# A change to a kernel

A Trainium2 kernel in raw Bass. Each change is traced through the code before it is run; then its result is given, and at the end why.

## The inputs

From the reference program:

~~~python
D_MODEL = 1024
BATCH = 1
SEQ = 1024
DEPTH = 1
MEM_LEN = 256
EPS = 1e-6
D_MIX = D_MODEL
D_CONV = D_MIX // 2
CONV_HEADS = 8
CONV_WIDTH = 31
D_SSM = D_MIX - D_CONV
SSM_GROUP = 16
N_SSM_GROUPS = D_SSM // SSM_GROUP
SSM_STATE = 64
N_XHEADS = 4
XHEAD_DIM = D_MODEL // N_XHEADS
N_EXPERT_GROUPS = 4
EXPERTS_PER_GROUP = 8
N_EXPERTS = N_EXPERT_GROUPS * EXPERTS_PER_GROUP
TOP_K = 2
D_EXPERT = D_MODEL // 2
MOE_BLOCK = 128
kernel_name = "hymba_conformer_s5_hmoe_block"
~~~

The reference program's inputs, by name, type and shape:

~~~text
x: float32 [1, 1024, 1024]
mem: float32 [1, 256, 1024]
norm_mix_w: float32 [1, 1024]
w_in: float32 [1, 1024, 1536]
conv_w: float32 [1, 31, 512]
conv_b: float32 [1, 512]
conv_ln_w: float32 [1, 512]
conv_ln_b: float32 [1, 512]
ssm_A_re: float32 [1, 32, 64]
ssm_A_im: float32 [1, 32, 64]
ssm_log_dt: float32 [1, 32]
ssm_B_re: float32 [1, 32, 64, 16]
ssm_B_im: float32 [1, 32, 64, 16]
ssm_C_re: float32 [1, 32, 16, 64]
ssm_C_im: float32 [1, 32, 16, 64]
ssm_D: float32 [1, 32, 16]
ssm_glu_w: float32 [1, 32, 16, 32]
w_out: float32 [1, 1024, 1024]
norm_x_w: float32 [1, 1024]
norm_mem_w: float32 [1, 1024]
xq_w: float32 [1, 1024, 1024]
xk_w: float32 [1, 1024, 1024]
xv_w: float32 [1, 1024, 1024]
xo_w: float32 [1, 1024, 1024]
norm_ffn_w: float32 [1, 1024]
router_group_w: float32 [1, 1024, 4]
router_group_b: float32 [1, 4]
router_expert_w: float32 [1, 1024, 32]
router_expert_b: float32 [1, 4, 8]
moe_w1: float32 [1, 32, 1024, 512]
moe_w3: float32 [1, 32, 1024, 512]
moe_w2: float32 [1, 32, 512, 1024]
final_norm_w: float32 [1024]
~~~

## The kernel

This version passes the check below. Parts that the changes do not touch are left out, as marked.

~~~python
from contextlib import ExitStack
import numpy as np
import concourse.bass as bass
from concourse import mybir
F32 = mybir.dt.float32
F32R = mybir.dt.float32r
I32 = mybir.dt.int32
ALU = mybir.AluOpType
ACT = mybir.ActivationFunctionType
AX = mybir.AxisListType
P = 128
KB = 1024
# ... lines 13 to 22 left out
def hymba_layer(nc, x, mem, norm_mix_w, w_in, conv_w, conv_b, conv_ln_w, conv_ln_b,
# ... lines 24 to 27 left out
    _, S, D = x.shape
    M = mem.shape[1]
    TAPS, DC = conv_w.shape[1:]
    G, NS, CH = B_re.shape[1:]
    NG = router_group_w.shape[2]
    NE = router_expert_w.shape[2]
    EPG = NE // NG
    F = moe_w1.shape[3]
    EPS = 1e-6
    NT = S // P
    KD = D // P
    KC = DC // P
# ... lines 40 to 42 left out
    HD = D // NH
# ... lines 44 to 46 left out
    Q4 = KC
    GQ = P // CH
    PQ = GQ // 2
# ... lines 50 to 56 stand in the diff
    xn_rows = nc.dram_tensor("xn_rows", (S, D), F32, kind="Internal").ap()
    y_rows = nc.dram_tensor("y_rows", (2 * S, D), F32, kind="Internal").ap()
    base = (nc.sbuf_base + 63) // 64 * 64
    def sb(name, kb, shape, dt=F32):
        return nc.alloc_sbuf_tensor_at(name, shape, dt, offset=base + int(kb * KB))
    slab = [sb(f"slab{i}", 16 * i, [P, KD, BANK]) for i in range(3)]
    h = sb("h", 48, [P, NT, D])
# ... lines 64 to 70 left out
    mem_rows = sb("mem_rows", 68, [P, MT, D])
    xT = sb("xT", 80, [P, KD, S])
# ... lines 73 to 76 left out
    conv_acc = yT[:, KC:KD, :]
    c_raw = sb("c_raw", 112, [CH, 2, G * NS])
    PAD = TAPS - 1
    conv_in = sb("conv_in", 128, [P, KC, S + PAD])
    squares = sb("squares", 128, [P, 2, KC, BANK])
    u_perm = sb("u_perm", 144.5, [P, Q4, T, NC])
    b_raw = sb("b_raw", 144.5, [P, 2, NP, CH])
    rows_raw = sb("rows_raw", 146.5, [P, P])
# ... lines 85 to 91 stand in the diff
    phase = [sb("phase0", 172.5, [P, 2, PQ, NC]), sb("phase1", 44, [P, 2, PQ, NC])]
    bpow = sb("bpow", 176.5, [P, 2, PQ, P])
    kern = sb("kern", 180.5, [P, GQ, CH])
# ... lines 95 to 100 left out
    at = [195.25]
    def small(name, shape, dt=F32):
        n = int(np.prod(shape[1:])) * 4
        t = sb(name, at[0], shape, dt)
        at[0] += (n + 31) // 32 * 32 / KB
        assert base + at[0] * KB <= nc.sbuf_usable_end, (name, at[0])
# ... lines 107 to 109 left out
    par = small("par", [P, 5 * KD + 4 * KC])
# ... lines 111 to 117 left out
    stat = small("stat", [P, 3, NT])
# ... lines 119 to 132 left out
    xs = [sb("xs0", 40, [P, D]), sb("xs1", 88, [P, D])]
# ... lines 134 to 146 left out
    at[0] = 160.5
    def late(name, shape, dt=F32):
        n = int(np.prod(shape[1:])) * 4
        t = sb(name, at[0], shape, dt)
        at[0] += (n + 31) // 32 * 32 / KB
        assert at[0] <= 195.25, name
# ... lines 153 to 155 left out
    iota_n = late("iota_n", [P, P])
    assign_no = late("assign_no", [P, 2, NT])
# ... lines 158 to 166 left out
    rank = late("rank", [P, NT, NE])
    over = late("over", [P, NE, 7])
# ... lines 169 to 176 stand in the diff
    assert at[0] <= 188
    at[0] = 192
    gates = late("gates", [P, NT, 2])
    rows_of_block = late("rows_of_block", [P, 2, NB], I32)
    meta = late("meta", [P, MAXOV + 1], I32)
    gidx = [late(f"gidx{i}", [P, 1], I32) for i in range(2)]
    sidx = [late(f"sidx{i}", [P, 1], I32) for i in range(2)]
    fin_w = sb("fin_w", 203.25, [P, D])
    NRAW, NSPLIT = 6, 4
    HALF = KD // 2
    raw = [sb(f"raw{i}", 8 * i, [P, HALF, F]) for i in range(NRAW)]
    SPLIT_AT = (128, 144, 96, 112)
    w_hi = [sb(f"w_hi{i}", at_kb, [P, HALF, F], F32R) for i, at_kb in enumerate(SPLIT_AT)]
    w_lo = [sb(f"w_lo{i}", at_kb + 8, [P, HALF, F], F32R) for i, at_kb in enumerate(SPLIT_AT)]
    xg = [sb(f"xg{i}", 80 + 4 * i, [P, D]) for i in range(2)]
# ... lines 192 to 196 left out
    hid_hi = sb("hid_hi", 180, [P, KF, P], F32R)
    hid_lo = sb("hid_lo", 182, [P, KF, P], F32R)
# ... lines 199 to 206 stand in the diff
    bank_full = [sem(f"bank_full{i}") for i in range(8)]
    bank_free = [sem(f"bank_free{i}") for i in range(8)]
    bank_uses = [0] * 8
    use_of = {}
    consts_ready = sem("consts_ready")
    pool_step = sem("pool_step")
# ... lines 213 to 218 stand in the diff
    x_in = [sem(f"x_in{t}") for t in range(NT)]
    mem_in = sem("mem_in")
# ... lines 221 to 267 left out
    xn_out = [sem("xn_out0"), sem("xn_out1")]
# ... lines 269 to 273 left out
    sel_ready = sem("sel_ready")
    sel_used = sem("sel_used")
    class Norm:
        def __init__(self, name, *more):
            self.squares, self.var, self.root, self.rstd = (
                sem(f"{name}_{x}") for x in ("squares", "var", "root", "rstd"))
            if "scaled" in more:
                self.scaled = sem(f"{name}_scaled")
            if "stored" in more:
                self.stored = sem(f"{name}_stored")
    nx, nf = (Norm(n, "scaled", "stored") for n in ("nx", "nf"))
    nm, n1 = (Norm(n, "scaled") for n in ("nm", "n1"))
    n2 = Norm("n2")
    raw_in = [sem(f"raw_in{i}") for i in range(6)]
    hi_ready = sem("hi_ready")
    lo_ready = sem("lo_ready")
    piece_used = sem("piece_used")
    xg_in = [sem("xg_in0"), sem("xg_in1")]
    y_sent = [sem("y_sent0"), sem("y_sent1")]
    gidx_ready = sem("gidx_ready")
    sidx_ready = sem("sidx_ready")
    xg_turned = sem("xg_turned")
# ... lines 296 to 306 left out
    xg_clear = sem("xg_clear")
    rows_moved = sem("rows_moved")
    y_in = [sem(f"y_in{i}") for i in range(NY)]
    comb = sem("comb")
    out_ready = sem("out_ready")
    out_stored = [sem("out_stored0"), sem("out_stored1")]
    def full(eng, key):
        b, n = use_of[key]
        eng.wait_ge(bank_full[b], n)
        return bank[b]
    def wait_for(eng, s, n):
        if not (isinstance(n, int) and n <= 0):
            eng.wait_ge(s, n)
    def linker(eng, step):
        count = [0]
        def link(ins):
            count[0] += 1
            ins.then_inc(step, 1)
            eng.wait_ge(step, count[0])
# ... lines 326 to 328 left out
    slabs = [(w_in[0], 0, 0, None), (w_in[0], BANK, 1, None), (w_in[0], 2 * BANK, 2, None),
             (xk_w[0], 0, 0, ("g", KC - 1, 1)), (xk_w[0], BANK, 1, ("g", KC - 1, 1)),
# ... lines 331 to 340 left out
    with nc.Block() as block:
        @block.tensor
        def _(pe):
            def take(*banks):
                for b in banks:
                    if bank_uses[b]:
                        pe.wait_ge(bank_free[b], bank_uses[b])
            def give(b, ins, key):
                bank_uses[b] += 1
                use_of[key] = (b, bank_uses[b])
                ins.then_inc(bank_full[b], 1)
# ... lines 352 to 358 stand in the diff
                pe.wait_ge(norm.scaled, t + 1)
                take(*banks)
                for c in range(KD):
                    last = turn(bank[banks[c // 4]][:, (c % 4) * P:(c % 4 + 1) * P], src[:, c * P:(c + 1) * P])
                    if c == 3:
                        give(banks[0], last, (key, t, 0))
                bank_uses[banks[1]] += 1
# ... lines 366 to 372 stand in the diff
            give(2, last, "a_raw")
            pe.wait_ge(late_params_in, 16 * 3)
            for ri in range(2):
                for p in range(NP):
# ... lines 377 to 387 stand in the diff
                            last = nc.tensor.matmul(bank[b][:], slab[w][:, k, i * P:(i + 1) * P],
                                                    xT[:, k, half * BANK:(half + 1) * BANK],
# ... lines 390 to 392 left out
            for i in range(KC):
                for half in range(2):
                    b = 4 + half
                    take(b)
                    for k in range(KD):
                        last = nc.tensor.matmul(bank[b][:], slab[2][:, k, i * P:(i + 1) * P],
                                                xT[:, k, half * BANK:(half + 1) * BANK],
                                                start=(k == 0), stop=(k == KD - 1))
                    give(b, last, ("u", i, half))
            for t in range(MT):
                turn_rows(nm, mem_rows[:, t, :], t, (6, 7), "m")
            def setup(q):
# ... lines 405 to 410 left out
                for g2 in range(2):
                    take(g2)
                    rows = slice(g2 * NS, (g2 + 1) * NS)
# ... lines 414 to 439 left out
            def chunk_outputs(q):
# ... lines 441 to 444 left out
                for p in PAIRS:
# ... lines 446 to 448 left out
                    for ri in range(2):
                        for g2 in range(2):
                            rows = slice(g2 * NS, (g2 + 1) * NS)
# ... lines 452 to 479 left out
            def channel_means(src, ready, key):
                for half in range(2):
                    pe.wait_ge(ready, half + 1 if ready is not conv_done else KC)
# ... lines 483 to 525 left out
            pe.wait_ge(yconv_ready, KC)
# ... lines 527 to 556 left out
            for s in range(NT + 2):
# ... lines 558 to 588 left out
                if 0 <= t:
                    pe.wait_ge(nf.stored, t + 1)
# ... lines 591 to 609 left out
            give(1, nc.tensor.matmul(bank[1][:, 0:NT * NE], ones[:], mask, start=True, stop=True), "total")
            take(2)
            pe.wait_ge(sel_ready, 1)
# ... lines 613 to 615 left out
            last.then_inc(sel_used, 1)
            bank_uses[2] += 1
            take(*range(8))
            def turn_tokens(b, n, i):
                pe.wait_ge(xg_in[b], 16 * n)
# ... lines 621 to 623 left out
                last.then_inc(xg_turned, 1)
            def piece_ready(j, k):
                pe.wait_ge(hi_ready, 12 * j + k + 1)
                pe.wait_ge(lo_ready, 12 * j + k + 1)
                return w_hi[k % NSPLIT], w_lo[k % NSPLIT]
            def up(j, k, b, out, half):
# ... lines 630 to 634 left out
                last.then_inc(piece_used, 1)
# ... lines 636 to 640 left out
            def down(j, k, i):
# ... lines 642 to 644 left out
                for part in range(2):
# ... lines 646 to 653 left out
                    last.then_inc(piece_used, 1)
# ... lines 655 to 666 left out
            def next_block(j, s, final=False):
                i, b, k = 2 * j + 1 + s, 1 - s, 4 + 6 * s
                tokens_ready(i)
                up(j, k, b, bank[2][:], 0)
                turn_hidden(i - 1)
                up(j, k + 1, b, bank[2][:], 1)
                down(j, k + 2, i - 1)
                if not final:
                    turn_tokens(s, j + 2, i + 1)
                up(j, k + 4, b, bank[3][:], 0)
                up(j, k + 5, b, bank[3][:], 1)
# ... lines 678 to 682 left out
            for s in range(2):
                next_block(0, s)
            with pe.Fori(1, NE // 2 - 1) as j:
                for s in range(2):
                    next_block(j, s)
            next_block(NE // 2 - 1, 0, final=True)
            last_down(NE // 2 - 1)
            further = pe.value_load(meta[0:1, MAXOV:MAXOV + 1], min_val=0, max_val=MAXOV)
            with pe.Fori(0, MAXOV // 2) as o:
                with pe.If(2 * o < further):
                    turn_tokens(0, NE // 2 + o + 1, NE + 2 * o)
                    first_block(NE // 2 + o)
                    next_block(NE // 2 + o, 0, final=True)
                    last_down(NE // 2 + o)
        @block.sync
        def _(sp):
            def load_slab(n):
                w, c0, place, after = slabs[n]
                if after:
# ... lines 702 to 713 stand in the diff
            load_slab(3)
            load_slab(4)
# ... lines 716 to 740 left out
            for t in range(NT):
                sp.dma_start(h[:, t, :], x_rows[t]).then_inc(x_in[t], 16)
# ... lines 743 to 753 left out
            def load_half(j, k, weights, e, half):
                for part in (hi_ready, lo_ready):
                    wait_for(sp, part, 12 * j + k - NRAW + 1)
                n = HALF * F
                sp.dma_start(raw[k % NRAW][:].rearrange("p c f -> p (c f)"),
                             weights[bass.ds(e, 1)].rearrange("o (p c) f -> p (o c f)", p=P)
                             [:, half * n:(half + 1) * n]).then_inc(raw_in[k % NRAW], 16)
            def load_first(j, e):
                for k, (w, half) in enumerate(((w1, 0), (w1, 1), (w3, 0), (w3, 1))):
                    load_half(j, k, w, e, half)
            def load_next(j, s, e, before):
                for k, (w, n, half) in enumerate(((w1, e, 0), (w1, e, 1), (w2, before, 0), (w2, before, 1),
# ... lines 766 to 770 left out
            for half in range(2):
                full(sp, ("h2", NT - 1, half))
            load_first(0, 0)
            full(sp, ("h2T", NT - 2, 1))
            sp.wait_ge(xn_out[0], 16 * NT // 2)
            for s in range(2):
                load_next(0, s, 1 + s, s)
            with sp.Fori(1, NE // 2 - 1) as j:
                for s in range(2):
# ... lines 780 to 787 stand in the diff
                    e0, e1 = (sp.value_load(meta[0:1, bass.ds(2 * o + b, 1)], min_val=0, max_val=NE - 1)
                              for b in range(2))
# ... lines 790 to 792 left out
            sp.dma_start(fin_w[:], final_norm_w.partition_broadcast(P)).then_inc(final_w_in, 16)
# ... lines 794 to 800 left out
        def _(pool):
            link = linker(pool, pool_step)
            link(nc.gpsimd.memset(ident[:], 0.0))
# ... lines 804 to 812 stand in the diff
            for g in range(GQ):
                for e in range(2):
# ... lines 815 to 817 left out
            pool.wait_ge(nx.squares, NT)
            nc.gpsimd.memset(conv_in[:, :, 0:PAD], 0.0).then_inc(v_ready, 1)
            pool.wait_ge(nx.scaled, NT)
# ... lines 821 to 852 left out
            def tables(q):
# ... lines 854 to 887 left out
                for k in range(7):
                    w = 1 << k
                    power_up([e[:, ri, :, w:2 * w] for ri in range(2)], [e[:, ri, :, 0:w] for ri in range(2)],
                             [ph[:, ri, k, ps].unsqueeze(2).to_broadcast([P, PQ, w]) for ri in range(2)],
                             False, (PQ, w), phase_ready if k == 6 else None, q + 1)
            for i in range(KC):
                gated(i, 0)
                gated(i, 1)
                if i == 1:
# ... lines 897 to 905 stand in the diff
            nc.gpsimd.memset(ones[:], 1.0).then_inc(route_consts, 1)
            iota = dict(allow_small_or_imprecise_dtypes=True)
            nc.gpsimd.iota(iota_n[:], pattern=[[1, P]], base=0, channel_multiplier=0, **iota).then_inc(route_consts, 1)
# ... lines 909 to 914 stand in the diff
                    .then_inc(lo_ready, 1)
            last_token = pool.to_reg(S - 1)
            last_row = pool.to_reg(2 * S - 1)
            def fetch(b):
                pool.sem_inc(rows_moved, 1)
                nc.gpsimd.indirect_dma_start(
                    out=xg[b][:], out_offset=None, in_=xn_rows,
                    in_offset=bass.IndirectOffsetOnAxis(ap=gidx[b][:, 0:1], axis=0),
                    bounds_check=last_token, oob_is_err=False).then_inc(xg_in[b], 16)
            def send(b, i):
                pool.wait_ge(sidx_ready, i + 1)
                pool.wait_ge(yb_ready, i + 1)
                pool.sem_inc(rows_moved, 1)
                nc.gpsimd.indirect_dma_start(
# ... lines 929 to 938 stand in the diff
            for i in (2, 3):
# ... lines 940 to 991 stand in the diff
                nc.scalar.activation(scratch, src, ACT.Square, accum_out=st[:, 0, t:t + 1])\
                    .then_inc(norm.squares, 1)
# ... lines 994 to 996 left out
            def act_scale(norm, dst, src, t, st):
                act.wait_ge(norm.rstd, t + 1)
                nc.scalar.activation(dst, src, ACT.Copy, scale=st[:, 2, t:t + 1]).then_inc(norm.scaled, 1)
            act.wait_ge(x_in[0], 16)
            act_squares(nx, h[:, 0, :], 0, junk_x[:], stat)
            for t in range(NT):
                if t + 1 < NT:
                    act.wait_ge(x_in[t + 1], 16)
                    act_squares(nx, h[:, t + 1, :], t + 1, junk_x[:], stat)
                act_root(nx, t, stat)
# ... lines 1007 to 1010 left out
            act.wait_ge(nx.scaled, NT)
# ... lines 1012 to 1015 left out
            for i in range(KC):
                for half in range(2):
# ... lines 1018 to 1021 left out
                    nc.scalar.activation(conv_a[:], src[:], ACT.Copy).then_inc(conv_a_ready, 1)
                    act.wait_ge(conv_a_ready, n + 1)
                    nc.scalar.sem_inc(bank_free[half], 1)
# ... lines 1025 to 1027 left out
                    nc.scalar.sem_inc(bank_free[2 + half], 1)
            for q in range(NQ):
                for half in range(2):
                    src = full(act, ("u", q, half))
                    nc.scalar.activation(u_perm[:, q, :, half * NC // 2:(half + 1) * NC // 2],
                                         src[:].rearrange("p (c j) -> p j c", j=T), ACT.Copy).then_inc(u_ready, 1)
                    act.wait_ge(u_ready, 2 * q + half + 1)
                    nc.scalar.sem_inc(bank_free[4 + half], 1)
            for t in range(MT):
                for c in range(KD):
                    src = full(act, ("m", t, c // 4))
                    nc.scalar.activation(memT[:, c, t * P:(t + 1) * P], src[:, (c % 4) * P:(c % 4 + 1) * P], ACT.Copy,
                                         scale=par[:, 16 + c:17 + c]).then_inc(memT_ready, 1)
                    if c % 4 == 3:
                        act.wait_ge(memT_ready, t * KD + c + 1)
                        nc.scalar.sem_inc(bank_free[6 + c // 4], 1)
            def read_out(key, dst, src, ready, count, **how):
                b, _ = use_of[key]
                full(act, key)
                nc.scalar.activation(dst, src(bank[b]), how.pop("func", ACT.Copy), **how).then_inc(ready, 1)
                act.wait_ge(ready, count)
                nc.scalar.sem_inc(bank_free[b], 1)
# ... lines 1050 to 1115 left out
            def high_part(key, dst, ready, **how):
                src = full(act, key)
                nc.scalar.activation(dst, src[:], ACT.Copy, **how).then_inc(ready, 1)
# ... lines 1119 to 1141 left out
            for s in range(NT + 2):
                if s < NT:
# ... lines 1144 to 1146 left out
                    for hd in range(NH):
# ... lines 1148 to 1150 left out
                        if hd % 2:
                            act.wait_ge(exp_done, NH * s + hd + 1)
                            nc.scalar.sem_inc(bank_free[hd // 2], 1)
                if s + 1 < NT:
                    turned_high("h1T", s + 1, hT_hi, hT_hi_ready)
                if s + 2 < NT:
                    act_scale(n1, x1s[:], h[:, s + 2, :], s + 2, stat)
                t = s - 1
                if 0 <= t < NT:
# ... lines 1160 to 1162 left out
                    act_squares(nf, h[:, t, :], t, junk[:], stat)
                    act_root(nf, t, stat)
                    if t >= 2:
                        full(act, ("h2T", t - 2, 1))
                        act.wait_ge(xn_out[t % 2], 16 * (t // 2))
                    act_scale(nf, xs[t % 2][:], h[:, t, :], t, stat)
                    act.wait_ge(nf.scaled, t + 1)
                    act.dma_start(xn_rows[t * P:(t + 1) * P, :], xs[t % 2][:]).then_inc(xn_out[t % 2], 16)
                t = s - 2
                if 0 <= t:
# ... lines 1173 to 1186 stand in the diff
            def gate_of(j, k):
                act.wait_ge(piece_used, 12 * j + k)
                nc.scalar.activation(gate_act[:], bank[2][:], ACT.Silu).then_inc(gate_ready, 1)
            def hidden_high(i):
                act.wait_ge(hid_turned, i + 1)
                nc.scalar.activation(hid_hi[:].rearrange("p f n -> p (f n)"), bank[4][:], ACT.Copy)\
                    .then_inc(hid_hi_ready, 1)
            def rows_out(j, k, b):
                act.wait_ge(piece_used, 12 * j + k)
                wait_for(act, y_sent[b], 16 * j)
# ... lines 1197 to 1204 stand in the diff
                split_high(j, 5)
                tokens_high(1, 2 * j + 1)
                split_high(j, 6)
                split_high(j, 7)
            def next_block(j, s, final=False):
                i, k = 2 * j + 1 + s, 4 + 6 * s
                hidden_high(i - 1)
                split_high(j, k + 4)
                gate_of(j, k + 2)
                split_high(j, k + 5)
                split_high(j, k + 6)
                rows_out(j, k + 4, s)
                split_high(j, k + 7)
                if not final:
                    tokens_high(s, i + 1)
                    split_high(j, k + 8)
                    split_high(j, k + 9)
# ... lines 1222 to 1229 stand in the diff
            with act.Fori(1, NE // 2 - 1) as j:
                for s in range(2):
                    next_block(j, s)
            next_block(NE // 2 - 1, 0, final=True)
            last_down(NE // 2 - 1)
# ... lines 1235 to 1240 stand in the diff
            act.wait_ge(comb, 1)
            act_squares(n2, h[:, 0, :], 0, junk_f[:], stat)
            for t in range(NT):
                if t + 1 < NT:
                    act.wait_ge(comb, t + 2)
                    act_squares(n2, h[:, t + 1, :], t + 1, junk_f[:], stat)
                act_root(n2, t, stat)
        @block.vector
        def _(dve):
            link = linker(dve, dve_step)
            V = nc.vector
            def ts(out, a, s1, s2, op0, op1=ALU.bypass):
                return V.tensor_scalar(out, a, s1, s2, op0, op1)
            def stt(out, a, s, b, op0, op1):
                return V.scalar_tensor_tensor(out=out, in0=a, scalar=s, in1=b, op0=op0, op1=op1)
            def tt(out, a, b, op):
                return V.tensor_tensor(out, a, b, op)
            def frees(key, ins):
                ins.then_inc(bank_free[use_of[key][0]], 1)
            def dve_var(norm, t, st):
                dve.wait_ge(norm.squares, t + 1)
                ts(st[:, 1, t:t + 1], st[:, 0, t:t + 1], 1.0 / D, EPS, ALU.mult, ALU.add).then_inc(norm.var, 1)
            def dve_rstd(norm, t, st):
                dve.wait_ge(norm.root, t + 1)
                V.reciprocal(st[:, 2, t:t + 1], st[:, 1, t:t + 1]).then_inc(norm.rstd, 1)
            def dve_store(norm, key, dst, t, c0):
                for b in range(2):
                    src = full(dve, (key, t, b))
                    w = par[:, c0 + 4 * b:c0 + 4 * b + 4].unsqueeze(2).to_broadcast([P, 4, P])
# ... lines 1270 to 1290 stand in the diff
            full(dve, "a_raw")
            link(V.tensor_copy(t16[:, 0:3], bank[2][:, 0:3 * NP].rearrange("p (i n) -> p i n", n=NP)))
            V.sem_inc(bank_free[2], 1)
            full(dve, "c_raw")
            c_turned = bank[3][:].rearrange("p (r n h) -> p r n h", r=2, n=NP)
            link(V.tensor_copy(ct[:, 0], c_turned[:, 0]))
            link(ts(ct[:, 1], c_turned[:, 1], -1.0, None, ALU.mult))
            V.sem_inc(bank_free[3], 1)
# ... lines 1299 to 1301 left out
            def expm1_poly(out, f):
                link(ts(out, f, 1.0 / 5040, None, ALU.mult))
                for c in (1.0 / 720, 1.0 / 120, 1.0 / 24, 1.0 / 6, 0.5, 1.0):
                    link(stt(out, out, c, f, ALU.add, ALU.mult))
            link(ts(z(3), ldt, LOG2E, ROUND, ALU.mult, ALU.add))
            link(ts(z(3), z(3), ROUND, None, ALU.subtract))
# ... lines 1308 to 1324 left out
            ts(z(4), z(4), -PI_LOW, PI_LOW, ALU.max, ALU.min).then_inc(trig_in, 1)
# ... lines 1326 to 1346 left out
            dve.wait_ge(late_params_in, 16 * 3)
# ... lines 1348 to 1370 left out
            V.sem_inc(setup_ready, 1)
# ... lines 1372 to 1384 left out
            def rotate(q):
# ... lines 1386 to 1394 left out
                V.sem_inc(bank_free[6], 1)
                V.sem_inc(bank_free[7], 1)
# ... lines 1397 to 1414 left out
                V.sem_inc(states_ready, 1)
# ... lines 1416 to 1419 left out
            def gated(q):
                for jh in range(2):
# ... lines 1422 to 1428 left out
                    V.sem_inc(bank_free[use_of[("glu", q, jh, 0)][0]], 1)
# ... lines 1430 to 1432 left out
            for half in range(2):
# ... lines 1434 to 1437 left out
                V.sem_inc(bank_free[use_of[("mean", half)][0]], 1)
# ... lines 1439 to 1441 left out
            for half in range(2):
                src = full(dve, ("lnvar", half))
                ts(ln_var[:, half], src[:], EPS, None, ALU.add).then_inc(ln_v, 1)
                dve.wait_ge(ln_v, half + 1)
                V.sem_inc(bank_free[use_of[("lnvar", half)][0]], 1)
# ... lines 1447 to 1459 left out
            def low_part(key, dst, high, ready, made, counts, scale=None):
# ... lines 1461 to 1469 left out
                V.sem_inc(bank_free[use_of[key][0]], 1)
# ... lines 1471 to 1480 left out
            for t in range(NT):
                dve.wait_ge(x_in[t], 32)
                for half in range(2):
# ... lines 1484 to 1487 left out
                    V.sem_inc(bank_free[use_of[("h1", t, half)][0]], 1)
# ... lines 1489 to 1499 left out
            for s in range(NT + 2):
# ... lines 1501 to 1518 left out
                if 0 <= t < NT:
                    for half in range(2):
# ... lines 1521 to 1524 left out
                        V.sem_inc(bank_free[use_of[("h2", t, half)][0]], 1)
# ... lines 1526 to 1564 left out
            total = bank[1][:, 0:NT * NE].rearrange("p (t e) -> p t e", e=NE)
# ... lines 1566 to 1568 left out
            V.sem_inc(bank_free[1], 1)
            full(dve, "rank")
            link(tt(rank[:], bank[0][:, 0:NT * NE].rearrange("p (t e) -> p t e", e=NE), offs[:, 0:NT], ALU.add))
            V.sem_inc(bank_free[0], 1)
            further, upto_e, shift_e, first_e = ev[:, 0], ev[:, 1], ev[:, 2], ev[:, 3]
# ... lines 1574 to 1578 left out
            link(tt(shift_e, shift_e, iota_n[:, 0:NE], ALU.subtract))
            link(ts(shift_e, shift_e, float(NE - 1), float(P), ALU.add, ALU.mult))
            link(ts(first_e, iota_n[:, 0:NE], float(P), None, ALU.mult))
            link(ts(etmp[:], rank[:], float(P), None, ALU.is_ge))
            link(tt(etmp[:], etmp[:], shift_e.unsqueeze(1).to_broadcast([P, NT, NE]), ALU.mult))
            link(tt(rank[:], rank[:], etmp[:], ALU.add))
            link(tt(rank[:], rank[:], first_e.unsqueeze(1).to_broadcast([P, NT, NE]), ALU.add))
            for k in range(2):
                link(tt(etmp[:], rank[:], pick[:, k], ALU.mult))
                link(V.tensor_reduce(out=posf[:, 0, k], in_=etmp[:], axis=AX.X, op=ALU.add))
            link(V.tensor_copy(posi[:, 0], posf[:, 0]))
            link(ts(posi[:, 1], posi[:, 0], 7, None, ALU.logical_shift_right))
            link(ts(posi[:, 0], posi[:, 0], P - 1, None, ALU.bitwise_and))
            link(V.tensor_copy(posf[:], posi[:]))
            def spread(a, n):
                return a.rearrange("p k t -> p (k t)").unsqueeze(2).to_broadcast([P, 2 * NT, n])
            def count(n):
# ... lines 1596 to 1602 stand in the diff
            link(stt(slotv[:, 1], slots, -1.0, slotv[:, 0], ALU.add, ALU.add))
# ... lines 1604 to 1615 stand in the diff
                dve.wait_ge(xg_in[b], 16 * n)
                copy_rows(0, gidx[b], block, gidx_ready)
            def weigh_tokens(i):
                dve.wait_ge(xg_turned, i + 1)
                for half in range(2):
                    w = par[:, 48 + 4 * half:52 + 4 * half].unsqueeze(2).to_broadcast([P, 4, P])
# ... lines 1622 to 1628 left out
            def split_low(j, k):
                dve.wait_ge(hi_ready, 12 * j + k + 1)
                tt(w_lo[k % NSPLIT][:], raw[k % NRAW][:], w_hi[k % NSPLIT][:].bitcast(F32), ALU.subtract)\
                    .then_inc(lo_ready, 1)
            def gate_up(j, k, i):
                dve.wait_ge(gate_ready, i + 1)
                dve.wait_ge(piece_used, 12 * j + k)
# ... lines 1636 to 1656 left out
            def next_block(j, s, gather=False, final=False):
                i, k = 2 * j + 1 + s, 4 + 6 * s
                hidden_low(i - 1)
                split_low(j, k + 4)
                scatter_rows(j, s)
                split_low(j, k + 5)
                split_low(j, k + 6)
                if gather:
                    next_gather(s, j + 2, i + 3)
                if not final:
                    weigh_tokens(i + 1)
                split_low(j, k + 7)
                if not final:
                    tokens_low(s, i + 1)
                    split_low(j, k + 8)
                gate_up(j, k + 6, i)
                if not final:
                    split_low(j, k + 9)
            def last_down(j):
                hidden_low(2 * j + 1)
# ... lines 1677 to 1702 stand in the diff
            def combine(t):
                dve.wait_ge(y_in[t % NY], 16 * (t // NY + 1))
# ... lines 1705 to 1720 stand in the diff
         "ssm_D", "ssm_glu_w", "w_out", "norm_x_w", "norm_mem_w", "xq_w", "xk_w", "xv_w", "xo_w",
         "norm_ffn_w", "router_group_w", "router_group_b", "router_expert_w", "router_expert_b",
# ... lines 1723 to 1735 left out
~~~

## The check

Each version is built for the chip and then run in the instruction-level simulator with its race detector on. The run must end, and the outputs must be finite and agree with the reference within bounds. A version can fail by a data race, a semaphore race, a deadlock, NaN or inf, wrong values, a read of memory that it has not written, or a refusal by the build. The simulator fills memory that was never written with NaN and refuses most reads of bytes that still belong to an earlier tile.

## Change 1, to the kernel above

~~~diff
--- before.py
+++ after.py
@@ -50,7 +50,7 @@
     NP = G // 2
     NR = NG + NE
     MAXOV = 2 * S // P
-    NB = NE + MAXOV
+    NB = NE + MAXOV + 2
     assert CH * T == P and 2 * NS == P and NC == P and S == 2 * BANK and D == 2 * BANK
     u_bounce = nc.dram_tensor("u_bounce", (Q4, GQ, CH, T, NC), F32, kind="Internal").ap()
     y_bounce = nc.dram_tensor("y_bounce", (Q4, GQ, CH, T, NC), F32, kind="Internal").ap()
@@ -85,7 +85,7 @@
     taps_raw = sb("taps_raw", 147, [P, P])
     a_raw = sb("a_raw", 147.5, [NP, 3, P])
     dt_raw = sb("dt_raw", 149, [NP, 2])
-    xs0 = [sb(f"xs0_{i}", 150 + 4 * i, [P, D]) for i in range(2)]
+    xs0 = [sb(f"xs0_{i}", at_kb, [P, D]) for i, at_kb in enumerate((150, 154, 164.5, 168.5))]
     lift = [sb("lift0", 160.5, [P, 2, PQ, P]), sb("lift1", 32, [P, 2, PQ, P])]
     toep = [sb("toep0", 164.5, [P, GQ, P]), sb("toep1", 36, [P, GQ, P])]
     readout = [sb("readout0", 168.5, [P, 2, PQ, P]), sb("readout1", 40, [P, 2, PQ, P])]
@@ -169,8 +169,8 @@
     ev = late("ev", [P, 5, NE])
     posi = late("posi", [P, 2, 2, NT], I32)
     posf = late("posf", [P, 2, 2, NT])
-    row_of = sb("row_of", 88, [P, 2 * NT, P])
-    block_of = sb("block_of", 188, [P, 2 * NT, NB])
+    row_of = sb("row_of", 88, [P, 2 * NT, P], F32R)
+    block_of = sb("block_of", 188, [P, 2 * NT, NB], F32R)
     slotv = late("slotv", [P, 2, NB])
     ovcmp = late("ovcmp", [P, MAXOV, NE])
     ovf = late("ovf", [P, MAXOV + 1])
@@ -199,8 +199,8 @@
     yb = [sb("yb0", 184, [P, D]), sb("yb1", 92, [P, D])]
     NY = 4
     ytile = [sb(f"ytile{i}", 80 + 8 * i, [P, 2, D]) for i in range(NY)]
-    otile = [sb(f"otile{i}", 112 + 4 * i, [P, D]) for i in range(2)]
-    junk_f = sb("junk_f", 120, [P, D])
+    otile = [sb(f"otile{i}", 112 + 4 * i, [P, D]) for i in range(4)]
+    junk_f = sb("junk_f", 128, [P, D])
     bank = [nc.alloc_psum_tensor(f"bank{i}", [P, BANK], F32) for i in range(8)]
     def sem(name):
         return nc.alloc_semaphore(name)
@@ -213,6 +213,7 @@
     dve_step = sem("dve_step")
     act_step = sem("act_step")
     params_in = sem("params_in")
+    poles_in = sem("poles_in")
     late_params_in = sem("late_params_in")
     braw_in = sem("braw_in")
     glu_in = sem("glu_in")
@@ -352,7 +353,7 @@
             def turn(out, src, n=P):
                 return nc.tensor.transpose(out, src, ident[0:n, 0:n])
             pe.wait_ge(consts_ready, 1)
-            pe.wait_ge(params_in, 16 * 12)
+            pe.wait_ge(params_in, 16 * 9)
             give(0, turn(bank[0][:, 0:48], rows_raw[0:48, :], 48), "par")
             give(1, turn(bank[1][:, 0:TAPS * KC], taps_raw[0:TAPS * KC, :], TAPS * KC), "taps")
             def turn_rows(norm, src, t, banks, key):
@@ -366,7 +367,8 @@
                 use_of[(key, t, 1)] = (banks[1], bank_uses[banks[1]])
                 last.then_inc(bank_full[banks[1]], 1)
             for t in range(NT):
-                turn_rows(nx, xs0[t % 2], t, (4, 5) if t % 2 else (6, 7), "x")
+                turn_rows(nx, xs0[t % 4], t, (4, 5) if t % 2 else (6, 7), "x")
+            pe.wait_ge(poles_in, 16 * 3)
             pe.wait_ge(consts_ready, 3)
             for i in range(3):
                 last = turn(bank[2][:, i * NP:(i + 1) * NP], a_raw[:, i, :], NP)
@@ -377,11 +379,12 @@
                     o = (ri * NP + p) * CH
                     last = turn(bank[3][:, o:o + CH], c_raw[:, ri, p * P:(p + 1) * P], CH)
             give(3, last, "c_raw")
-            pe.wait_ge(nx.stored, NT)
             for n in range(2):
                 slab_loaded(pe, n)
             for i in range(KC):
                 for half in range(2):
+                    if i == 0:
+                        pe.wait_ge(nx.stored, (half + 1) * NT // 2)
                     for w, b in ((0, half), (1, 2 + half)):
                         take(b)
                         for k in range(KD):
@@ -702,12 +705,18 @@
                     full(sp, after)
                 sp.dma_start(slab[place][:], col_major(w, c0, BANK)).then_inc(slab_in[place], 16)
             x_rows = x[0].rearrange("(t p) d -> t p d", p=P)
-            for t in range(4):
+            for t in range(NT):
                 sp.dma_start(h[:, t, :], x_rows[t]).then_inc(x_in[t], 16)
+            sp.dma_start(a_raw[:, 0, :], A_re[0].rearrange("(n g) p -> n (g p)", g=2)).then_inc(poles_in, 16)
+            sp.dma_start(a_raw[:, 1, :], A_im[0].rearrange("(n g) p -> n (g p)", g=2)).then_inc(poles_in, 16)
+            sp.dma_start(dt_raw[:], log_dt[0].rearrange("(n g) -> n g", g=2)).then_inc(poles_in, 16)
             load_slab(0)
-            for t in range(4, NT):
-                sp.dma_start(h[:, t, :], x_rows[t]).then_inc(x_in[t], 16)
             load_slab(1)
+            sp.dma_start(c_raw[:, 0, :].rearrange("h (g p) -> h g p", p=NS),
+                         C_re[0].rearrange("g h p -> h g p")).then_inc(late_params_in, 16)
+            sp.dma_start(c_raw[:, 1, :].rearrange("h (g p) -> h g p", p=NS),
+                         C_im[0].rearrange("g h p -> h g p")).then_inc(late_params_in, 16)
+            sp.dma_start(par[:, 48:56], norm_ffn_w[0].rearrange("(p c) -> p c", p=P)).then_inc(late_params_in, 16)
             load_slab(2)
             sp.wait_ge(nx.scaled, 7)
             sp.dma_start(mem_rows[:], mem[0].rearrange("(t p) d -> p t d", p=P)).then_inc(mem_in, 16)
@@ -780,8 +789,7 @@
                     load_next(j, s, 2 * j + 1 + s, 2 * j + s)
             load_next(NE // 2 - 1, 0, NE - 1, NE - 2)
             load_last(NE // 2 - 1, NE - 1)
-            full(sp, "total")
-            sp.wait_ge(gidx_ready, 1)
+            sp.wait_ge(gidx_ready, 3)
             further = sp.value_load(meta[0:1, MAXOV:MAXOV + 1], min_val=0, max_val=MAXOV)
             with sp.Fori(0, MAXOV // 2) as o:
                 with sp.If(2 * o < further):
@@ -804,9 +812,16 @@
             nc.gpsimd.affine_select(out=ident[:], in_=ident[:], compare_op=ALU.not_equal, fill=1.0, base=0,
                                     pattern=[[-1, P]], channel_multiplier=1).then_inc(consts_ready, 1)
             nc.gpsimd.memset(means[:], 1.0 / DC).then_inc(consts_ready, 1)
+            for w, r in ((norm_mix_w, 0), (norm_x_w, 8), (norm_mem_w, 16), (norm_ffn_w, 24)):
+                pool.dma_start(rows_raw[r:r + KD, :], w[0].rearrange("(c p) -> c p", p=P)).then_inc(params_in, 16)
+            for i, w in enumerate((conv_b, conv_ln_w, conv_ln_b, ssm_D.rearrange("a g c -> a (g c)"))):
+                pool.dma_start(rows_raw[32 + 4 * i:36 + 4 * i, :],
+                               w[0].rearrange("(c p) -> c p", p=P)).then_inc(params_in, 16)
+            pool.dma_start(taps_raw[0:TAPS * KC, :], conv_w[0].rearrange("k (c p) -> (k c) p", p=P))\
+                .then_inc(params_in, 16)
             for ri, b in enumerate((B_re, B_im)):
                 pool.dma_start(b_raw[:, ri], b[0].rearrange("(n g) p h -> (g p) n h", g=2)).then_inc(braw_in, 16)
-            pool.wait_ge(params_in, 16 * 12)
+            pool.wait_ge(poles_in, 16 * 3)
             nc.gpsimd.tensor_copy(a_raw[:, 2, :].rearrange("n (g p) -> n g p", g=2),
                                   dt_raw[:].unsqueeze(2).to_broadcast([NP, 2, NS])).then_inc(consts_ready, 1)
             link(nc.gpsimd.memset(glu_lhs[:], 0.0))
@@ -897,9 +912,7 @@
                     tables(0)
             for q in range(1, NQ):
                 tables(q)
-            full(pool, ("router", NT - 1))
-            for b in range(2):
-                pool.wait_ge(xn_out[b], 16 * NT // 2)
+            full(pool, ("s", NT - 1, 1))
             link(nc.gpsimd.memset(upper[:], 1.0))
             nc.gpsimd.affine_select(out=upper[:], in_=upper[:], compare_op=ALU.is_gt, fill=0.0, base=0,
                                     pattern=[[1, P]], channel_multiplier=-1).then_inc(route_consts, 1)
@@ -909,6 +922,8 @@
             nc.gpsimd.iota(assign_no[:], pattern=[[1, 2], [2 * P, NT]], base=1, channel_multiplier=2, **iota)\
                 .then_inc(route_consts, 1)
             nc.gpsimd.iota(limits[:], pattern=[[P, 7]], base=P, channel_multiplier=0, **iota).then_inc(route_consts, 1)
+            for b in range(2):
+                nc.gpsimd.memset(xg[b][:], 0.0).then_inc(xg_clear, 1)
             for k in range(NSPLIT):
                 pool.wait_ge(hi_ready, k + 1)
                 nc.gpsimd.tensor_tensor(out=w_lo[k][:], in0=raw[k][:], in1=w_hi[k][:].bitcast(F32), op=ALU.subtract)\
@@ -929,10 +944,9 @@
                     out=y_rows, out_offset=bass.IndirectOffsetOnAxis(ap=sidx[b][:, 0:1], axis=0),
                     in_=yb[b][:], in_offset=None,
                     bounds_check=last_row, oob_is_err=False).then_inc(y_sent[b], 16)
-            pool.wait_ge(sel_used, 1)
+            pool.wait_ge(xg_clear, 2)
             for b in range(2):
-                nc.gpsimd.memset(xg[b][:], 0.0).then_inc(xg_clear, 1)
-            pool.wait_ge(xg_clear, 2)
+                pool.wait_ge(xn_out[b], 16 * NT // 2)
             for b in range(2):
                 pool.wait_ge(gidx_ready, b + 1)
                 fetch(b)
@@ -940,52 +954,39 @@
                 pool.wait_ge(gidx_ready, i + 1)
                 pool.wait_ge(xg_turned, i - 1)
                 fetch(i % 2)
-            with pool.Fori(0, NE // 2 - 2) as j:
+            with pool.Fori(0, NE // 2 - 1) as j:
                 for b in range(2):
                     send(b, 2 * j + b)
                     pool.wait_ge(gidx_ready, 2 * j + b + 5)
                     pool.wait_ge(xg_turned, 2 * j + b + 3)
                     fetch(b)
-            for i in range(NE - 4, NE):
+            for i in range(NE - 2, NE):
                 send(i % 2, i)
             further = pool.value_load(meta[0:1, MAXOV:MAXOV + 1], min_val=0, max_val=MAXOV)
             with pool.Fori(0, MAXOV // 2) as o:
                 with pool.If(2 * o < further):
                     for b in range(2):
-                        pool.wait_ge(gidx_ready, NE + 2 * o + b + 1)
+                        pool.wait_ge(gidx_ready, NE + 2 * o + b + 3)
+                        pool.wait_ge(xg_turned, NE + 2 * o + b + 1)
                         fetch(b)
                     for b in range(2):
                         send(b, NE + 2 * o + b)
                     for b in range(2):
                         pool.wait_ge(y_sent[b], 16 * (NE // 2 + 1) + 16 * o)
+                        pool.wait_ge(xg_in[b], 16 * (NE // 2 + 2) + 16 * o)
             for b in range(2):
                 pool.wait_ge(y_sent[b], 16 * (NE // 2))
+                pool.wait_ge(xg_in[b], 16 * (NE // 2 + 1))
             nc.gpsimd.memset(pool_mark[:], 0.0).then_inc(over_done, 1)
             out_rows = out[0].rearrange("(t p) d -> t p d", p=P)
             for t in range(NT):
                 pool.wait_ge(out_ready, t + 1)
-                pool.dma_start(out_rows[t], otile[t % 2][:]).then_inc(out_stored[t % 2], 16)
+                pool.dma_start(out_rows[t], otile[t % 4][:]).then_inc(out_stored[t % 2], 16)
             for b in range(2):
                 pool.wait_ge(out_stored[b], 16 * NT // 2)
         @block.scalar
         def _(act):
             link = linker(act, act_step)
-            rows = ((norm_mix_w, 0), (norm_x_w, 8), (norm_mem_w, 16), (norm_ffn_w, 24))
-            for w, r in rows:
-                act.dma_start(rows_raw[r:r + KD, :], w[0].rearrange("(c p) -> c p", p=P)).then_inc(params_in, 16)
-            for i, w in enumerate((conv_b, conv_ln_w, conv_ln_b, ssm_D.rearrange("a g c -> a (g c)"))):
-                act.dma_start(rows_raw[32 + 4 * i:36 + 4 * i, :],
-                               w[0].rearrange("(c p) -> c p", p=P)).then_inc(params_in, 16)
-            act.dma_start(taps_raw[0:TAPS * KC, :], conv_w[0].rearrange("k (c p) -> (k c) p", p=P))\
-                .then_inc(params_in, 16)
-            act.dma_start(a_raw[:, 0, :], A_re[0].rearrange("(n g) p -> n (g p)", g=2)).then_inc(params_in, 16)
-            act.dma_start(a_raw[:, 1, :], A_im[0].rearrange("(n g) p -> n (g p)", g=2)).then_inc(params_in, 16)
-            act.dma_start(dt_raw[:], log_dt[0].rearrange("(n g) -> n g", g=2)).then_inc(params_in, 16)
-            act.dma_start(c_raw[:, 0, :].rearrange("h (g p) -> h g p", p=NS),
-                           C_re[0].rearrange("g h p -> h g p")).then_inc(late_params_in, 16)
-            act.dma_start(c_raw[:, 1, :].rearrange("h (g p) -> h g p", p=NS),
-                           C_im[0].rearrange("g h p -> h g p")).then_inc(late_params_in, 16)
-            act.dma_start(par[:, 48:56], norm_ffn_w[0].rearrange("(p c) -> p c", p=P)).then_inc(late_params_in, 16)
             def act_squares(norm, src, t, scratch, st):
                 if t > 0:
                     act.wait_ge(norm.squares, t)
@@ -1173,14 +1174,20 @@
                     read_out(("router", t), logits[:, t, :], lambda b: b[:, 0:NR], logit_ready, t + 1)
                 if s < NT:
                     turned_high("pT", s, pT_hi, pT_hi_ready)
+            def split_high(j, k):
+                act.wait_ge(raw_in[k % NRAW], 16 * (2 * j + k // NRAW + 1))
+                wait_for(act, piece_used, 12 * j + k - NSPLIT + 1)
+                nc.scalar.activation(w_hi[k % NSPLIT][:], raw[k % NRAW][:], ACT.Copy).then_inc(hi_ready, 1)
+            for half in range(2):
+                full(act, ("h2", NT - 1, half))
+            for k in range(2):
+                split_high(0, k)
             act.wait_ge(rexp_in, 1)
             nc.scalar.activation(gsel[:, 0], gsel[:, 0], ACT.Exp).then_inc(rexp_out, 1)
             act.wait_ge(rexp_in, 2)
             nc.scalar.activation(col[:, 6], col[:, 6], ACT.Exp).then_inc(rexp_out, 1)
-            def split_high(j, k):
-                act.wait_ge(raw_in[k % NRAW], 16 * (2 * j + k // NRAW + 1))
-                wait_for(act, piece_used, 12 * j + k - NSPLIT + 1)
-                nc.scalar.activation(w_hi[k % NSPLIT][:], raw[k % NRAW][:], ACT.Copy).then_inc(hi_ready, 1)
+            for k in range(2, NSPLIT):
+                split_high(0, k)
             def tokens_high(b, i):
                 act.wait_ge(xw_ready, i + 1)
                 nc.scalar.activation(x_hi[b][:], xw[:], ACT.Copy).then_inc(x_hi_ready, 1)
@@ -1197,8 +1204,6 @@
                 nc.scalar.activation(yb[b][:, 0:BANK], bank[5][:], ACT.Copy)
                 nc.scalar.activation(yb[b][:, BANK:D], bank[6][:], ACT.Copy).then_inc(yb_ready, 1)
             def first_block(j):
-                for k in range(NSPLIT):
-                    split_high(j, k)
                 tokens_high(0, 2 * j)
                 split_high(j, 4)
                 gate_of(j, 2)
@@ -1222,8 +1227,6 @@
             def last_down(j):
                 hidden_high(2 * j + 1)
                 rows_out(j, 12, 1)
-            for half in range(2):
-                full(act, ("h2", NT - 1, half))
             first_block(0)
             for s in range(2):
                 next_block(0, s)
@@ -1235,6 +1238,8 @@
             further = act.value_load(meta[0:1, MAXOV:MAXOV + 1], min_val=0, max_val=MAXOV)
             with act.Fori(0, MAXOV // 2) as o:
                 with act.If(2 * o < further):
+                    for k in range(NSPLIT):
+                        split_high(NE // 2 + o, k)
                     first_block(NE // 2 + o)
                     next_block(NE // 2 + o, 0, final=True)
                     last_down(NE // 2 + o)
@@ -1270,21 +1275,23 @@
                     link(tt(dst[:, 4 * b:4 * b + 4], src[:].rearrange("p (c n) -> p c n", n=P), w, ALU.mult))
                     V.sem_inc(bank_free[use_of[(key, t, b)][0]], 1)
                 V.sem_inc(norm.stored, 1)
-            full(dve, "par")
-            link(V.tensor_copy(par[:, 0:48], bank[0][:, 0:48]))
-            V.sem_inc(bank_free[0], 1)
             dve_var(nx, 0, stat)
-            for t in range(NT + 1):
-                if t < NT:
-                    if t + 1 < NT:
-                        dve_var(nx, t + 1, stat)
-                    dve_rstd(nx, t, stat)
-                    dve.wait_ge(nx.rstd, t + 1)
-                    if t >= 2:
-                        full(dve, ("x", t - 2, 1))
-                    ts(xs0[t % 2][:], h[:, t, :], stat[:, 2, t:t + 1], None, ALU.mult).then_inc(nx.scaled, 1)
-                if t > 0:
-                    dve_store(nx, "x", xT[:, :, (t - 1) * P:t * P], t - 1, 0)
+            for s in range(NT + 3):
+                if s < NT:
+                    if s + 1 < NT:
+                        dve_var(nx, s + 1, stat)
+                    dve_rstd(nx, s, stat)
+                    dve.wait_ge(nx.rstd, s + 1)
+                    if s >= 4:
+                        full(dve, ("x", s - 4, 1))
+                    ts(xs0[s % 4][:], h[:, s, :], stat[:, 2, s:s + 1], None, ALU.mult).then_inc(nx.scaled, 1)
+                t = s - 3
+                if t == 0:
+                    full(dve, "par")
+                    link(V.tensor_copy(par[:, 0:48], bank[0][:, 0:48]))
+                    V.sem_inc(bank_free[0], 1)
+                if t >= 0:
+                    dve_store(nx, "x", xT[:, :, t * P:(t + 1) * P], t, 0)
             full(dve, "taps")
             link(V.tensor_copy(taps[:], bank[1][:, 0:TAPS * KC]))
             V.sem_inc(bank_free[1], 1)
@@ -1596,7 +1603,7 @@
                 return iota_n[:, 0:n].unsqueeze(1).to_broadcast([P, 2 * NT, n])
             tt(row_of[:], count(P), spread(posf[:, 0], P), ALU.is_equal)
             link(tt(block_of[:], count(NB), spread(posf[:, 1], NB), ALU.is_equal))
-            tt(block_of[:], block_of[:], spread(assign_no[:], NB), ALU.mult).then_inc(sel_ready, 1)
+            tt(block_of[:], block_of[:].bitcast(F32), spread(assign_no[:], NB), ALU.mult).then_inc(sel_ready, 1)
             dve.wait_ge(sel_used, 1)
             slots = bank[2][:, 0:NB]
             link(ts(slotv[:, 0], slots, 0.0, float(NO_ROW), ALU.is_equal, ALU.mult))
@@ -1604,12 +1611,6 @@
             V.sem_inc(bank_free[2], 1)
             link(V.tensor_copy(rows_of_block[:, 1], slotv[:, 1]))
             link(ts(rows_of_block[:, 0], rows_of_block[:, 1], 1, None, ALU.logical_shift_right))
-            link(tt(ovcmp[:], iota_n[:, 0:MAXOV].unsqueeze(2).to_broadcast([P, MAXOV, NE]),
-                    upto_e.unsqueeze(1).to_broadcast([P, MAXOV, NE]), ALU.is_ge))
-            link(V.tensor_reduce(out=ovf[:, 0:MAXOV], in_=ovcmp[:], axis=AX.X, op=ALU.add))
-            link(ts(ovf[:, 0:MAXOV], ovf[:, 0:MAXOV], float(NE - 1), None, ALU.min))
-            link(V.tensor_copy(ovf[:, MAXOV:MAXOV + 1], ev[:, 1, NE - 1:NE]))
-            link(V.tensor_copy(meta[:], ovf[:]))
             def copy_rows(which, dst, block, ready):
                 V.tensor_copy(dst[:], rows_of_block[:, which, bass.ds(block, 1)]).then_inc(ready, 1)
             def next_gather(b, n, block):
@@ -1677,26 +1678,30 @@
                 scatter_rows(j, 1)
             copy_rows(0, gidx[0], 0, gidx_ready)
             copy_rows(0, gidx[1], 1, gidx_ready)
+            link(tt(ovcmp[:], iota_n[:, 0:MAXOV].unsqueeze(2).to_broadcast([P, MAXOV, NE]),
+                    upto_e.unsqueeze(1).to_broadcast([P, MAXOV, NE]), ALU.is_ge))
+            link(V.tensor_reduce(out=ovf[:, 0:MAXOV], in_=ovcmp[:], axis=AX.X, op=ALU.add))
+            link(ts(ovf[:, 0:MAXOV], ovf[:, 0:MAXOV], float(NE - 1), None, ALU.min))
+            link(V.tensor_copy(ovf[:, MAXOV:MAXOV + 1], ev[:, 1, NE - 1:NE]))
+            link(V.tensor_copy(meta[:], ovf[:]))
             next_gather(0, 1, 2)
             first_block(0, gather=True)
             for s in range(2):
                 next_block(0, s, gather=True)
-            with dve.Fori(1, NE // 2 - 2) as j:
+            with dve.Fori(1, NE // 2 - 1) as j:
                 for s in range(2):
                     next_block(j, s, gather=True)
-            for s in range(2):
-                next_block(NE // 2 - 2, s)
             next_block(NE // 2 - 1, 0, final=True)
             last_down(NE // 2 - 1)
             count = dve.value_load(meta[0:1, MAXOV:MAXOV + 1], min_val=0, max_val=MAXOV)
             with dve.Fori(0, MAXOV // 2) as o:
                 with dve.If(2 * o < count):
                     j = NE // 2 + o
-                    for b in range(2):
-                        next_gather(b, j, 2 * j + b)
                     for k in range(NSPLIT):
                         split_low(j, k)
                     first_block(j)
+                    for b in range(2):
+                        next_gather(b, j + 1, 2 * j + 2 + b)
                     next_block(j, 0, final=True)
                     last_down(j)
             dve.wait_ge(final_w_in, 16)
@@ -1705,16 +1710,17 @@
                 link(stt(h[:, t, :], ytile[t % NY][:, 0], gates[:, t, 0:1], h[:, t, :], ALU.mult, ALU.add))
                 stt(h[:, t, :], ytile[t % NY][:, 1], gates[:, t, 1:2], h[:, t, :], ALU.mult, ALU.add).then_inc(comb, 1)
             combine(0)
+            combine(1)
             for t in range(NT):
-                if t + 1 < NT:
-                    combine(t + 1)
+                if t + 2 < NT:
+                    combine(t + 2)
                 dve_var(n2, t, stat)
                 dve_rstd(n2, t, stat)
                 dve.wait_ge(n2.rstd, t + 1)
                 dve.wait_ge(comb, t + 1)
-                if t >= 2:
-                    dve.wait_ge(out_stored[t % 2], 16 * (t // 2))
-                stt(otile[t % 2][:], h[:, t, :], stat[:, 2, t:t + 1], fin_w[:], ALU.mult, ALU.mult)\
+                if t >= 4:
+                    dve.wait_ge(out_stored[t % 2], 16 * (t // 2 - 1))
+                stt(otile[t % 4][:], h[:, t, :], stat[:, 2, t:t + 1], fin_w[:], ALU.mult, ALU.mult)\
                     .then_inc(out_ready, 1)
 NAMES = ["x", "mem", "norm_mix_w", "w_in", "conv_w", "conv_b", "conv_ln_w", "conv_ln_b",
          "ssm_A_re", "ssm_A_im", "ssm_log_dt", "ssm_B_re", "ssm_B_im", "ssm_C_re", "ssm_C_im",
~~~

### Trace

1. The hunks, in order.
 - NB: 48 to 50.
 - xs0: four slots, at 150, 154, 164.5 and 168.5.
 - row_of and block_of: now F32R.
 - otile: four slots, 112 to 128. junk_f moves to 128.
 - New semaphore poles_in; params_in threshold 12 to 9 DMAs.
 - PE: xs0[t % 4]; nx.stored waited in halves.
 - SP: all x tiles first, then poles, slabs and c_raw.
 - SP: full "total" replaced by gidx_ready 3.
 - Pool: parameter DMAs; an earlier start for the routing constants; xg memset and xn_out waits moved; fetch loop 15 trips; overflow thresholds; otile[t % 4].
 - ACT: parameter DMAs removed; split_high of the first four pieces moved.
 - DVE: three-tile lag in the norm; bitcast in block_of; meta moved; gather counts; combine two ahead; out_stored threshold.

2. Sizes. NE=32 and MAXOV=16, so NB=50. block_of is 16*50*4 = 3200 bytes from 188 KiB, ending at 191.125, below gates at 192. xs0[2] and xs0[3] cover 164.5 to 172.5, which is toep0 and readout0. Can a later writer there overtake the PE's reads? DVE reaches its setup code only after full("x", 7, 1); Pool's tables(0) follows gated(1, .), which needs PE projections issued after all the transposes. MATMULs complete in program order. Closed for those writers.

3. F32R. `tt(block_of[:], block_of[:].bitcast(F32), ...)` reads 0/1 and writes assignment numbers up to 1+1+1792+254 = 2048, which need at most 11 significant bits. The Trainium skill does not say how many bits F32R keeps. The matmul at lines 613 to 615 is left out. No fault is shown.

4. Parameter counts. rows_raw takes 4+4 DMAs and taps_raw one, giving 9. poles_in gets 3 and late_params_in gets 3. Pool copies dt_raw after poles_in 48, and PE waits for poles_in 48 and consts_ready 3. Every wait is for the whole total, so no partial mix meets it.

5. Norm pipeline. At s=0,1,2 DVE only scales; at s=3 it copies par and stores tile 0. At s=4 it needs x0 transposed before overwriting xs0[0]. At s=6 it needs x2, whose banks 6 and 7 were freed at s=3. At s=7 it needs x3, whose banks were freed at s=4. No cycle. PE's half 0 needs tokens 0 to 511, tiles 0 to 3, and waits for nx.stored 4; half 1 waits for 8.

6. Meta. DVE writes gidx 1 and 2, links the meta chain, then next_gather gives gidx_ready 3. SP's wait for 3 therefore follows meta. Pool waits for higher gidx_ready values before its load, and PE and ACT come after data fetched that way.

7. Gathers. DVE makes 2+1+1+2+28 = 34 increments. Pool fetches 2+2+30 = 34; at j=14, b=1 it waits for gidx_ready 34 and xg_turned 32, and PE's last main turn is index 31, the 32nd. Overflow o=0: PE waits for xg_in 16*17, DVE next_gather waits for the same, and Pool waits for gidx_ready 35 and 36 and then xg_turned 33 and 34. At o=7 the blocks are 48 and 49, inside NB=50. End waits of 16*(18+o) agree. Sends cover 30 then 30 and 31. Sound.

8. ACT splits. Do w_hi[0] at 128 and w_hi[1] at 144 land on data still read by the router? The preceding loop ends with read_out(("router", 7)), so PE's router work is done on ACT's own path. Pool's subtraction waits for hi_ready. Closed on the printed lines.

9. xs[1] is at 88 and row_of covers 88 to 96. The old Pool lines waited for both xn_out before raising route_consts; the new ones wait only before fetch. Does anything else order the last store of xs[1] before DVE's row_of write? ACT waits only to 48 at t=7, and SP waits for xn_out[0] alone. No printed DVE line waits for xn_out[1] at 64. Lines 1526 to 1564 are left out and might hold one, so this stays an open, serious possibility rather than a settled fault.

10. otile. DVE writes `otile[t % 4]` and for t >= 4 waits `out_stored[t % 2], 16 * (t // 2 - 1)`. At t=4 that is out_stored[0] >= 16, meant to say that store 0 has landed. Pool issues store t upon out_ready t+1 with `.then_inc(out_stored[t % 2], 16)` and no wait for earlier stores. Out_ready 3 was raised at t=2, so store 2 may already be in flight on the same out_stored[0].

11. Can a mix of increments meet that 16? The Trainium skill's DMA page says each transfer's 16 increments come from SDMA engines that finish independently, and that with two DMAs in flight on one semaphore a wait for the first can pass on the second's early completions. For example, 15 from store 0 plus 1 from store 2 meets 16 while one share of otile[0] is still being read. Then stt overwrites otile[0].

12. Same at other trips: t=5 waits for out_stored[1] >= 16 with stores 1 and 3 both possibly in flight; t=7 waits for 32 with stores 1, 3 and 5. The old code at t=2 waited for 16 when only store 0 had been issued on that semaphore, and at t=4 for 32, all of what was outstanding. So the old thresholds were unambiguous and the new ones are not. No other wait on the DVE path separates the stores: combine waits concern y_in, and n2 waits concern statistics.

13. Weighing. Gather counts, norm lag, meta and splits close. The row_of race rests partly on left-out lines. The out_stored wait is ambiguous entirely on printed lines, on every schedule in which store 2 is issued before DVE's t=4 wait. The forecast is a semaphore race at the wait on out_stored, with the xs[1]/row_of data race as the rival.

Verdict before the run: it fails with a semaphore race (chance of passing: 22 in 100).

### Result

The version failed with a data race.

~~~text
RaceCondition: Single-core race (core 0)
WRITE(row_of_154) without proper synchronization with prior op READ(xs1_123) that updates xn_out1 to 64, but this WRITE only waited on xn_out1 >= 48. The prior op is SDMA packets on HWDGE queue of Activation (qActDynamicHW) engines 0,1,2,3,4,5,6,7,8,9,10,11,12,13,14,15 (#11 on engine 0).
Prior Instruction I-5741 : ACT DMACopy wait:S[nf_scaled]>=8 out=[dt.float32@xn_rows_set+917504:[[1024, 128], [1, 1024]]] in=[dt.float32@xs1_123_set:[[1024, 128], [1, 1024]]] queue=qActDynamicHW mode=Copy oob_is_err=True cce_op=AluOpType.bypass single_packet=False ant_dge_precooked=True  update:S[xn_out1]+=16
Current Instruction I-7736 : DVE TensorTensor wait:S[dve_step]>=353 out=[dt.float32r@row_of_154_set:[[2048, 128], [1, 2048]]] in=[dt.float32@iota_n_138_set:[[128, 128], [0, 16], [1, 128]], dt.float32@posf_153_set:[[32, 128], [1, 16], [0, 128]]] op=AluOpType.is_equal 
~~~

## Trying a fix

Step 9 found it: I-5741's READ of xs1 raises xn_out1 to 64, while I-7736's WRITE of row_of holds only 48. DVE itself must wait for 64; Pool's early start stays. The still-hidden mix of steps 10 to 12 needs out_stored counts covering every store issued.

~~~diff
--- before.py
+++ after.py
@@ -1602,4 +1602,5 @@
             def count(n):
                 return iota_n[:, 0:n].unsqueeze(1).to_broadcast([P, 2 * NT, n])
+            dve.wait_ge(xn_out[1], 16 * NT // 2)
             tt(row_of[:], count(P), spread(posf[:, 0], P), ALU.is_equal)
             link(tt(block_of[:], count(NB), spread(posf[:, 1], NB), ALU.is_equal))
@@ -1720,5 +1721,5 @@
                 dve.wait_ge(comb, t + 1)
                 if t >= 4:
-                    dve.wait_ge(out_stored[t % 2], 16 * (t // 2 - 1))
+                    dve.wait_ge(out_stored[t % 2], 16 * (t // 2))
                 stt(otile[t % 4][:], h[:, t, :], stat[:, 2, t:t + 1], fin_w[:], ALU.mult, ALU.mult)\
                     .then_inc(out_ready, 1)
~~~

Four stores raise xn_out[1] to 64, and none needs row_of, so the DVE wait closes the race without a cycle. At t = 4 the other wait asks for 32, stores 0 and 2 together; store 4 is issued only after it, so no foreign increment can fill the count. The four slots stay, and no semaphore is added. The remaining risk is another fault past this point, in the overflow loop or in buffers that rest on left-out lines. Chance of passing: 73 in 100.

The patched version failed with a semaphore race.

~~~text
SemaphoreRace: DVE (I-7772) increments semaphore 226:lo_ready from 4 to 5 and is not ordered after SP (I-3815)'s wait for it >= 2, which can be met by Pool (I-4693) (incremented it to 2) and also by this update: on hardware the wait may pass after either.
~~~

### A second try, on top of the first

The first fault is gone; this one was hidden. SP's load_half(0, 7) waits for lo_ready >= 2, counting Pool's splits. DVE's split_low(0, 4), the update from 4 to 5, must follow those increments or SP's wait. Its path back runs through hi_ready 5, the turned tokens and fetch(0); piece_used 1 covers only Pool's first split. Before the change, Pool's memsets of xg followed its four splits, so the wait for xg_clear 2 ahead of the fetches covered them too. The change moved the memsets in front of the splits, and a DMA issue does not wait for them to complete. Pool must wait for lo_ready NSPLIT before fetching. That keeps the early memset and also serves PE's waits in piece_ready on the same counts.

~~~diff
--- before.py
+++ after.py
@@ -946,4 +946,5 @@
                     bounds_check=last_row, oob_is_err=False).then_inc(y_sent[b], 16)
             pool.wait_ge(xg_clear, 2)
+            pool.wait_ge(lo_ready, NSPLIT)
             for b in range(2):
                 pool.wait_ge(xn_out[b], 16 * NT // 2)
~~~

Pool's wait counts its own four increments, and DVE's fifth follows the fetched tokens, so it comes after both that wait and the increments SP counts. No cycle arises: ACT's first four splits need neither fetched tokens nor used pieces. No space or semaphore is added. What weighs against it is a further hidden race in the expert loop, the overflow path or the final combine, where some ordering lines are left out. Chance of passing: 72 in 100.

The patched version passed the check.

The passing run confirms that the three waits together leave no reported race; no hunk was run alone, and the patched version was not run on a chip. The patch cures both reported faults. Waiting for 32 at t=4 also holds `otile[0]` for store 2. From t=4 on the wait is that of the passing kernel, so of its waits only those at t=2 and t=3 are gone. The mix did not need counts that cover every store: one semaphore for each `otile` slot would also have removed it, without holding a slot for another slot's store. "DVE itself must wait for 64" is too strong: another engine could wait for 64 before a signal that DVE awaits ahead of the `row_of` write. "Pool must wait" is too strong: another engine on that path could wait for the four splits. The path partly rests on left-out `first_block` lines.

## Why change 1 failed

The rule behind the first fault, from the Trainium skill's DMA page, is that only the full completion increment shows a transfer done. In the passing kernel the Pool waits for both `xn_out` totals stood before the `iota` that fills `iota_n`, which the `row_of` write reads. That is the likely protection; the DVE wait on `route_consts` is not printed. A run on a chip could be harmed: an overwritten source would put wrong values in the last rows of `xn_rows` (not run).

The rule behind the second fault: an increment that a `wait_ge` did not count is safe when it is ordered after the wait, or after the increments that the wait counted. `lo_ready` has two writers, Pool and DVE, so DVE's increments needed one of these orders. The wait on `xg_clear` gave the second only while the memsets followed the splits on Pool.

The trace in hindsight. Step 9 found the exact pair, the bytes and the missing 64, but left it as "an open, serious possibility", and step 13 ranked it below `out_stored`. It allowed that a left-out DVE wait might supply the order; the message shows that none did. Moving the printed Pool waits was no evidence that a duplicate stood elsewhere.

Step 13 also ranked badly by program order: the `row_of` write comes in routing, far ahead of the output loop, so it is met first.

The trace missed the `lo_ready` race. Step 1 lists the moved `xg` memset, but no step asks what the wait on `xg_clear` had ordered besides the memset. Step 8 calls the splits closed after looking at their buffers and at Pool's wait for `hi_ready`, but not at `lo_ready`, and step 13 repeats that.

Steps 10 to 12 count correctly: at t=4 the wait for 16 can be met with stores 0 and 2 both in flight. No run reported this, since both failing runs stopped at other faults, and the second already carried the new threshold. In the patched version the wait is `16 * (t // 2)`, the sum of all stores issued on that semaphore by then.

To carry over. When a change moves a wait on a DMA's completion later, list the later writers over the DMA's source and the later readers and writers of its destination, and check that each is still ordered after the full count, by its own wait or through another engine's. When it moves an instruction whose completion a later wait counts, list what else that wait ordered. Of two suspected faults that are about equally likely, expect the one that the run reaches first to be reported.
